# A change to a kernel

A Trainium2 kernel in raw Bass. Each change is traced through the code before it is run; then its result is given, and at the end why.

## The inputs

From the reference program:

~~~python
D_MODEL = 1024
BATCH = 1
SEQ = 128
DEPTH = 1
DEC_BATCH = 1
DEC_SEQ = 512
PAST_LEN = 256
GRID_W = 64
HEAD_DIM = 64
GROUP_W = D_MODEL // 4
D_MIX = 4 * GROUP_W
H_A = GROUP_W // HEAD_DIM
DK_A = HEAD_DIM
DV_A = HEAD_DIM
W_A = H_A * HEAD_DIM
H_B = GROUP_W // HEAD_DIM
DK_B = HEAD_DIM
DV_B = HEAD_DIM
W_B = H_B * HEAD_DIM
H_C = GROUP_W // HEAD_DIM
DK_C = HEAD_DIM
DV_C = HEAD_DIM
W_C = H_C * HEAD_DIM
W_D = GROUP_W
GDN_CONV = 5
HYENA_CONV = 3
HYENA_ORDER = 2
CHUNK = 64
HGRN_CHUNK = 16
POS_BANDS = 16
POS_DIM = 1 + 2 * POS_BANDS
FILTER_HIDDEN = 64
HYENA_TARGET = 1e-2
HYENA_FAST_DECAY = 0.3
HYENA_SLOW_DECAY = 1.5
N_EXPERTS = 64
TOP_K = 8
D_EXPERT = 128
D_SHARED = 128
ROUTED_SCALE = 2.5
EPS = 1e-6
IN_SIZES = (W_A, W_A, W_A, W_A, 2 * H_A, 2 * H_A,
            W_B, W_B, W_B, 2 * W_B,
            W_C, W_C, W_C, W_C, 2 * H_C, 2 * H_C,
            3 * W_D)
N_IN = 4 * W_A + 4 * H_A + 5 * W_B + 4 * W_C + 4 * H_C + 3 * W_D
~~~

The reference program's inputs, by name, type and shape:

~~~text
x_prompt: float32 [1, 128, 1024]
x_sample: float32 [1, 512, 1024]
c: float32 [1, 1024]
state_gdn: float32 [1, 1, 2, 4, 64, 64]
state_hgrn: float32 [1, 1, 2, 4, 64, 64]
state_mlstm_c: float32 [1, 1, 2, 4, 64, 64]
state_mlstm_n: float32 [1, 1, 2, 4, 64]
state_mlstm_m: float32 [1, 1, 2, 4]
c_ctx: float32 [1024]
norm1_g: float32 [1, 1024]
norm2_g: float32 [1, 1024]
w_mod: float32 [1, 1024, 6144]
b_mod: float32 [1, 6144]
w_in: float32 [1, 1024, 4128]
gdn_conv: float32 [1, 5, 768]
gdn_a_log: float32 [1, 2, 4]
gdn_dt_bias: float32 [1, 2, 4]
gdn_norm_g: float32 [1, 64]
hgrn_lb_logits: float32 [1, 2, 256]
hgrn_norm_g: float32 [1, 64]
mlstm_f_bias: float32 [1, 2, 4]
mlstm_norm_g: float32 [1, 64]
hyena_conv: float32 [1, 3, 768]
filt_w1: float32 [1, 33, 64]
filt_b1: float32 [1, 64]
filt_w2: float32 [1, 64, 64]
filt_b2: float32 [1, 64]
filt_w3: float32 [1, 64, 1024]
filt_freq: float32 [1, 64]
hyena_d: float32 [1, 2, 256]
w_out: float32 [1, 1024, 1024]
router_w: float32 [1, 1024, 64]
router_bias: float32 [1, 64]
exp_w_gate: float32 [1, 64, 1024, 128]
exp_w_up: float32 [1, 64, 1024, 128]
exp_w_down: float32 [1, 64, 128, 1024]
sh_w_gate: float32 [1, 1024, 128]
sh_w_up: float32 [1, 1024, 128]
sh_w_down: float32 [1, 128, 1024]
final_g: float32 [1024]
~~~

## The kernel

This version passes the check below. Parts that the changes do not touch are left out, as marked.

~~~python
import concourse.bass as bass
from concourse import mybir
from contextlib import ExitStack
import numpy as np
P = 128
D = 1024
KT = D // P
NT = 5
TOK = NT * P
SMP = 512
GW = 64
NE = 64
# ... lines 13 to 15 left out
LV = 7
EPS = 1e-6
# ... lines 18 to 23 left out
def shape_constants():
    a = np.arange(P)
    row, col = a[:, None], a[None, :]
    strict, run = np.zeros((P, 2, LV, P)), np.zeros((P, 2, LV + 1, P))
# ... lines 28 to 38 left out
    after = np.stack([row > col, row < col], 1)
    parts = dict(ident=np.eye(P), ones=np.ones((P, P)), blk=row // HD == col // HD, strict=strict,
                 run=run, big=big, after=after)
# ... lines 42 to 53 left out
    f5, i5 = dft(SMP)
# ... lines 55 to 79 left out
def trunk_program(nc, T):
# ... lines 81 to 90 left out
    with ctx:
# ... lines 92 to 101 left out
            def done(self, ins):
                self.n += 1
                ins.then_inc(self.sem, 1)
                self.eng.wait_ge(self.sem, self.n)
        PS = ctx.enter_context(nc.psum_tensor("PS", [P, 8, 512], F))
# ... lines 107 to 111 left out
        ident, ones, blk = at["ident"], at["ones"], at["blk"]
        strict = at["strict"].rearrange("p (d l n) -> p d l n", d=2, l=LV)
        run = at["run"].rearrange("p (d l n) -> p d l n", d=2, l=LV + 1)
        big = at["big"].rearrange("p (d n) -> p d n", d=2)
        after = at["after"].rearrange("p (d n) -> p d n", d=2)
        ARENA = 53200 - sum(CONST_W.values())
        arena = sb("arena", ARENA)
# ... lines 119 to 124 left out
        def part(start, words):
            return arena[:, start:start + words]
        x_at, y_at, r1_at, r2_at, r3_at = region(5120), region(5120), region(15360), region(19300), region(1500)
        par_at = region(ARENA - top[0])
        par_end = [par_at]
        def small(words):
            a = par_end[0]
            par_end[0] += words
            assert par_end[0] <= ARENA, par_end[0] - ARENA
            return part(a, words)
        xt = part(x_at, 5120).rearrange("p (t d) -> p t d", t=NT)
        yT = part(y_at, 5120).rearrange("p (k n) -> p k n", k=KT)
        hT = part(r1_at, 5120).rearrange("p (k n) -> p k n", k=KT)
        hTp = part(r1_at + 5120, 4096).rearrange("p (k n) -> p k n", k=KT)
        w_slot = [part(r1_at + 9216 + 2048 * i, 2048).rearrange("p (k n) -> p k n", k=KT) for i in range(3)]
        mod_slot = [part(r2_at + 8192 * i, 8192).rearrange("p (k n) -> p k n", k=KT) for i in range(2)]
        cond = small(16).rearrange("p (c k) -> p c k", c=2)
        scond = small(16).rearrange("p (k c) -> p k c", c=2)
        g1p, g2p = small(8), small(8)
        bmod = small(48).rearrange("p (j k) -> p j k", j=6)
        modT = small(96).rearrange("p (j k c) -> p j k c", j=6, k=KT)
        scl = small(16).rearrange("p (k c) -> p k c", c=2)
        sumsq, rstd = small(8), small(8)
# ... lines 148 to 155 left out
        PRE_W = SMP + P + 6
        CONV_W = PRE_W - 4
# ... lines 158 to 163 left out
        pre = keep(6 * PRE_W).rearrange("p (k n) -> p k n", k=6)
        qkT = keep(4 * TOK).rearrange("p (k n) -> p k n", k=4)
        vT = keep(2 * TOK).rearrange("p (k n) -> p k n", k=2)
        hqT = keep(2 * TOK).rearrange("p (k n) -> p k n", k=2)
        fgate = keep(NT * 512).rearrange("p (t n) -> p t n", t=NT)
        hv = keep(NT * MW).rearrange("p (t n) -> p t n", t=NT)
        mqkT = keep(4 * TOK).rearrange("p (k n) -> p k n", k=4)
        mv = keep(NT * 4 * 65).rearrange("p (t h n) -> p t h n", t=NT, h=4)
        hy = keep(4 * TOK).rearrange("p (k n) -> p k n", k=4)
# ... lines 173 to 185 stand in the diff
        w_in_sem = [sem(f"w_in{i}") for i in range(3)]
        small_in, proj_ready, proj_taken, pads_zero = sem("small_in"), sem("proj_ready"), sem("proj_taken"), sem("pads_zero")
# ... lines 188 to 195 stand in the diff
        rows_in, rows_T, rows_zero, taps_ready = sem("rows_in"), sem("rows_T"), sem("rows_zero"), sem("taps_ready")
        rows = part(r2_at + 16700, 768)
        tapsT = small(60).rearrange("p (k r) -> p k r", k=6)
        prm_raw, prm = small(24), small(24)
        lb_row = part(x_at, 512)
        lbn = small(8)
        silu_done, sq_done, l2_sum, l2_eps, l2_root, k_unit = (sem(n) for n in
            ("silu_done", "sq_done", "l2_sum", "l2_eps", "l2_root", "k_unit"))
        hy_conv, hy_out, tr_ready, tr_taken, prm_in = (sem(n) for n in
            ("hy_conv", "hy_out", "tr_ready", "tr_taken", "prm_in"))
        softin, softabs, softexp, softlog, scal_ready, scal_ps = (sem(n) for n in
            ("softin", "softabs", "softexp", "softlog", "scal_ready", "scal_ps"))
        spi = small(NT * 16).rearrange("p (t g h) -> p t g h", t=NT, g=4)
        spa = small(NT * 16).rearrange("p (t g h) -> p t g h", t=NT, g=4)
        beta = small(NT * 8).rearrange("p (t d h) -> p t d h", t=NT, d=2)
        gl = small(NT * 16).rearrange("p (d t w h) -> p d t w h", d=2, t=NT, w=2)
        cs = small(NT * 16).rearrange("p (d t w h) -> p d t w h", d=2, t=NT, w=2)
        tot = small(NT * 16).rearrange("p (d t w h) -> p d t w h", d=2, t=NT, w=2)
        egc = small(NT * 8).rearrange("p (d t h) -> p d t h", d=2, t=NT)
        beg = small(NT * 8).rearrange("p (d t h) -> p d t h", d=2, t=NT)
        cc = small(NT * 8).rearrange("p (d t h) -> p d t h", d=2, t=NT)
        nalog = small(8)
        scal_done, egc_done, alog_exp, beta_done, fo_done = (sem(n) for n in
            ("scal_done", "egc_done", "alog_exp", "beta_done", "fo_done"))
# ... lines 220 to 229 left out
        pool_area = {"u1": (r1_at + 8960, 6400), "u2": (x_at, 5120), "u3": (r3_at, 1500), "s": (r2_at, 3876)}
        used = {k: 0 for k in pool_area}
        def scratch(where, words):
            a, n = pool_area[where]
            used[where] += words
            assert used[where] <= n, (where, used[where])
            return part(a + used[where] - words, words)
        def heads(ap):
            return ap.rearrange("p (h n) -> p h n", h=4)
        gS = scratch("s", 4 * 2 * P).rearrange("p (s d pt n) -> p s d pt n", s=2, d=2, pt=2)
        hS = scratch("s", 4 * 2 * P).rearrange("p (s d pt n) -> p s d pt n", s=2, d=2, pt=2)
        mS = scratch("s", 4 * 260).rearrange("p (s d pt n) -> p s d pt n", s=2, d=2, pt=2)
        states_zero, states_in = sem("states_zero"), sem("states_in")
        gDG, gX, gDT, gMT = (heads(scratch("u1", 512)) for _ in range(4))
        gEGB = [heads(scratch("u1" if i == 0 else "u2", 512)) for i in range(2)]
        gMS = [heads(scratch("u1", 512)) for _ in range(2)]
        gT, gTT, gP, gBK = (heads(scratch("u1", 512)) for _ in range(4))
        gAT = [heads(scratch("u1" if i == 0 else "u2", 512)) for i in range(2)]
# ... lines 248 to 254 stand in the diff
        def kq_banks(b):
            return PS[:, b:b + 2, 0:256]
        def by_par(ap):
            return ap.rearrange("p (par pt) n -> p par (pt n)", par=2)
        mDC, mWD = (heads(scratch("u3", 512)) for _ in range(2))
        mWT, mX = heads(scratch("s", 512)), heads(scratch("u2", 512))
        mqd, mkw = (scratch("u2", 256).rearrange("p (pt n) -> p pt n", pt=2) for _ in range(2))
        mtmp = scratch("u3", 256)
        mst = small(16).rearrange("p (s d h) -> p s d h", s=2, d=2)
        m_raw = small(8)
        mmx, mmu, mden = small(4), small(4), small(4)
        mex = small(12).rearrange("p (k h) -> p k h", k=3)
# ... lines 267 to 270 left out
        hE = scratch("u1", 2 * (LV + 1) * P).rearrange("p (pt l n) -> p pt l n", pt=2, l=LV + 1)
        hQE = scratch("u1", 2 * (LV + 1) * P).rearrange("p (pt l n) -> p pt l n", pt=2, l=LV + 1)
        hKE = scratch("u1", 2 * LV * P).rearrange("p (pt l n) -> p pt l n", pt=2, l=LV)
        hAT = heads(scratch("u1", 512))
        hlt, hkt, hkT, hkd = (scratch("u2", 256) for _ in range(4))
        (h_lt, h_kt, h_x, h_kT, h_e, h_ek, h_kTs, h_qe, h_ke, h_kd, h_lvl, h_merge, h_o, h_st, h_otaken,
         h_staken) = (sem("h_" + n) for n in "lt kt x kT e ek kTs qe ke kd lvl merge o st otaken staken".split())
        norm_row = small(3 * HD).rearrange("p (m n) -> p m n", m=3)
        ho_ss = small(3 * 20)
        (n_in, n_sq, n_ss, n_root, n_on, n_tr, n_taken) = (sem("n_" + x) for x in "in sq ss root on tr taken".split())
        MIX = [0, 1, 2]
        sq_at = x_at + 3840
# ... lines 283 to 286 left out
        with nc.Block() as block:
            @block.sync
            def _(sp):
# ... lines 290 to 303 left out
                sp.dma_start(rows[5:8, :], T["hyena_conv"].rearrange("a t n -> (a t) n")).then_inc(rows_in, 16)
# ... lines 305 to 362 left out
            def _(pe):
# ... lines 364 to 375 left out
                for k in range(KT):
# ... lines 377 to 379 left out
                    for t in range(NT):
                        dst = PS[:, k % 2, t * P:(t + 1) * P] if t < 4 else PS[:, 2 + k % 2, 0:P]
                        mm = pe.transpose(dst, xt[:, t, k:D:KT], ident)
                    mm.then_inc(xT_ready, 1)
                pe.wait_ge(rows_in, 48)
# ... lines 385 to 390 stand in the diff
                    if i == 0:
                        if kind == "s":
                            pe.wait_ge(small_in, 32)
                        else:
                            s = slotted.index(g)
# ... lines 396 to 402 left out
                    if n >= 3:
                        pe.wait_ge(proj_taken, n - 2)
                    if kind == "f":
                        for k in range(KT):
                            pe.matmul(PS[:, b0, :], w[:, k, i * P:(i + 1) * P], hT[:, k, 0:SMP], start=(k == 0), stop=(k == KT - 1))
                        for k in range(KT):
                            mm = pe.matmul(PS[:, b1, 0:P], w[:, k, i * P:(i + 1) * P], hT[:, k, SMP:TOK],
                                           start=(k == 0), stop=(k == KT - 1))
                    else:
                        src = hTp if name in ("ib", "fb") and i < 4 else hT
                        if src is hTp:
                            pe.wait_ge(hTp_done, KT)
                        rhs = w_small if kind == "s" else w
                        for k in range(KT):
                            mm = pe.matmul(PS[:, b0, 0:rhs.shape[2]], src[:, k, i * P:(i + 1) * P], rhs[:, k, :],
                                           start=(k == 0), stop=(k == KT - 1))
                    mm.then_inc(proj_ready, 1)
                    if n in SUM_AFTER:
                        j = SUM_AFTER.index(n)
                        if j == 0:
                            pe.wait_ge(mod_taken, 2)
                        pe.wait_ge(mod2_mul, 2 * KT * (j + 1))
                        for m in range(KT):
                            for c in range(2):
# ... lines 427 to 465 stand in the diff
                    pe.matmul(PS[:, 0, :], ones, gDG.rearrange("p h n -> p (h n)"), start=True, stop=True).then_inc(g_row, 1)
                    for b, q in ((1, 2), (3, 0)):
                        for pt in range(2):
                            for par in range(2):
                                r = slice(HD * par, HD * par + HD)
                                mm = pe.matmul(PS[:, b + par, P * pt:P * pt + P], qkT[r, 2 + pt, c], qkT[r, q + pt, c],
                                               start=True, stop=True)
                    mm.then_inc(g_kq, 1)
                def mlstm_rows(u, n):
                    d, t, s = UNITS[u]
                    c = slice(t * P, (t + 1) * P)
                    if n == 0:
# ... lines 478 to 480 left out
                        pe.matmul(PS[:, 0, :], ones, mDC.rearrange("p h n -> p (h n)"), start=True, stop=True).then_inc(m_cb, 1)
                    elif n == 1:
                        for pt in range(2):
                            for par in range(2):
                                r = slice(HD * par, HD * par + HD)
# ... lines 486 to 488 left out
                    elif n == 2:
                        pe.wait_ge(m_dmu, u + 1)
                        pe.matmul(PS[:, 1, :], ones, mDC.rearrange("p h n -> p (h n)"), start=True, stop=True).then_inc(m_mb, 1)
                    elif n == 4:
# ... lines 493 to 504 left out
                        mm.then_inc(m_o, 1)
                    elif n == 5:
                        pe.wait_ge(m_kw, u + 1)
                        for pt in range(2):
                            mm = pe.matmul(PS[:, 0, 130 * pt:130 * pt + 130], mkw[:, pt, :],
                                           mv[:, t, 2 * pt:2 * pt + 2, :].rearrange("p h n -> p (h n)"), start=True, stop=True)
# ... lines 511 to 516 stand in the diff
                        if n > 0:
                            pe.wait_ge(g_tn, (LV - 1) * u + n)
                        elif u > 0:
                            pe.wait_ge(g_otaken, u)
                        for h in range(4):
                            mm = pe.matmul(PS[:, 5, P * h:P * h + P], gMS[n % 2][:, h, :], gT[:, h, :] if n else ident,
# ... lines 523 to 528 left out
                        elif u > 0:
# ... lines 530 to 534 left out
                        for h in range(4):
                            mm = pe.matmul(PS[:, 7, P * h:P * h + P], gP[:, h, :], gTT[:, h, :] if n else ident,
# ... lines 537 to 546 left out
                    for pt in range(2):
                        mm = pe.transpose(PS[:, 6, P * pt:P * pt + P], gwt[:, pt, :], ident)
# ... lines 549 to 616 left out
                for i, m in enumerate(MIX):
                    pe.wait_ge(n_on, i + 1)
                    for pt in range(2):
                        if i > 0:
                            pe.wait_ge(n_taken, 2 * (i - 1) + pt + 1)
                        for t in range(NT):
                            dst = PS[:, 2 * pt, t * P:(t + 1) * P] if t < 4 else PS[:, 2 * pt + 1, 0:P]
# ... lines 624 to 626 left out
            def _(dve):
# ... lines 628 to 633 left out
                dve.tensor_scalar(sumsq[:, 0:NT], sumsq[:, 0:NT], 1.0 / D, EPS, ALU.mult, ALU.add).then_inc(mean1, 1)
# ... lines 635 to 650 left out
                dve.tensor_copy(tapsT[:, :, :], PS[:, 5, 0:96].rearrange("p (k r) -> p k r", k=6)[:, :, 0:10]).then_inc(taps_ready, 1)
# ... lines 652 to 676 left out
                dve.wait_ge(proj_taken, 6)
                dve.wait_ge(taps_ready, 1)
                for tap in range(5):
                    for k in range(6):
                        src = pre[:, k, tap:tap + CONV_W]
# ... lines 682 to 692 left out
                dve.wait_ge(proj_taken, outputs_before(14))
                for g in range(2):
                    dve.tensor_tensor(spi[:, :, g, :], smt[:, :, g, :], spread(prm[:, 4 * g:4 * g + 4], 1, NT), ALU.add)
                    i = dve.tensor_tensor(spi[:, :, 2 + g, :], smt[:, :, 6 + g, :], spread(prm[:, 16 + 4 * g:20 + 4 * g], 1, NT), ALU.add)
                dve_order.done(i)
                dve.tensor_scalar(spi[:, :, 2:4, :], spi[:, :, 2:4, :], -1.0, None, ALU.mult).then_inc(softin, 1)
# ... lines 699 to 705 left out
                dve.wait_ge(softlog, 1)
                for d in range(2):
                    for w in range(2):
                        i = dve.scalar_tensor_tensor(out=gl[:, d, :, w, :], in0=spi[:, :, 2 * w + d, :], scalar=0.0,
                                                     in1=spa[:, :, 2 * w + d, :], op0=ALU.max, op1=ALU.add)
                dve_order.done(i)
                dve.wait_ge(alog_exp, 1)
                for d in range(2):
                    dve.tensor_scalar(gl[:, d, :, 1, :], gl[:, d, :, 1, :], -1.0, None, ALU.mult)
                    i = dve.scalar_tensor_tensor(out=gl[:, d, :, 0, :], in0=gl[:, d, :, 0, :], scalar=-1.0,
                                                 in1=spread(nalog[:, 4 * d:4 * d + 4], 1, NT), op0=ALU.mult, op1=ALU.mult)
                i.then_inc(scal_ready, 1)
                dve.wait_ge(scal_ps, 1)
                dve.tensor_copy(cs.rearrange("p d t w h -> p (d t w h)"), PS[:, 6, 0:80])
                dve.tensor_copy(tot.rearrange("p d t w h -> p (d t w h)"), PS[:, 6, 128:208]).then_inc(scal_done, 1)
                dve.wait_ge(scal_done, 1)
                dve.wait_ge(egc_done, 1)
                dve.wait_ge(beta_done, 1)
                for d in range(2):
# ... lines 725 to 753 stand in the diff
                dve.wait_ge(m_zero, 1)
                def gdn_diag(u):
                    d, t, s = UNITS[u]
                    dve.tensor_tensor(gDG, spread(ident, 1, 4), spread(cs[:, d, t, 0, :], 2, P), ALU.mult).then_inc(g_diag, 1)
                def gdn_decays(u):
                    d, t, s = UNITS[u]
                    gc, end = cs[:, d, t, 0, :], last_token(d)
# ... lines 761 to 764 left out
                    dve.tensor_tensor(gel, row[:, :, end:end + 1].rearrange("p h a -> p (h a)"), gc, ALU.subtract).then_inc(g_eld, 1)
# ... lines 766 to 768 left out
                def gdn_scores(u):
                    d, t, s = UNITS[u]
                    c = slice(t * P, (t + 1) * P)
# ... lines 772 to 776 left out
                    for par in range(2):
                        r = slice(HD * par, HD * par + HD)
                        i = dve.tensor_tensor(gqd[u % 2][r], qkT[r, 0:2, c], gEGB[u % 2][r, 2 * par:2 * par + 2, :], ALU.mult)
                    i.then_inc(g_qd, 1)
                def mlstm_c(u):
                    d, t, s = UNITS[u]
                    dve.tensor_tensor(mDC, spread(ident, 1, 4), spread(cc[:, d, t, :], 2, P), ALU.mult).then_inc(m_dc, 1)
                def mlstm_step(u, n):
                    d, t, s = UNITS[u]
                    c = slice(t * P, (t + 1) * P)
# ... lines 787 to 789 left out
                    if n == 1:
# ... lines 791 to 794 left out
                        dve.tensor_tensor(mDC, spread(ident, 1, 4), spread(mmu, 2, P), ALU.mult).then_inc(m_dmu, 1)
# ... lines 796 to 805 left out
                    elif n == 3:
                        dve.wait_ge(m_eq, u + 1)
                        dve.tensor_tensor(m0, tot[:, d, t, 1, :], row_end, ALU.add)
                        for par in range(2):
                            r = slice(HD * par, HD * par + HD)
# ... lines 811 to 815 left out
                    elif n == 5:
# ... lines 817 to 833 left out
                    elif n == 6:
                        dve.wait_ge(m_st, u + 1)
                        for pt in range(2):
                            for par in range(2):
                                r, n = slice(HD * par, HD * par + HD), 65 * par
                                i = dve.scalar_tensor_tensor(out=mS[r, s, d, pt, n:n + 65], in0=mS[r, s, d, pt, n:n + 65],
                                                             scalar=mex[r, 1, 2 * par + pt:2 * par + pt + 1],
# ... lines 841 to 850 stand in the diff
                    mlstm_c(u)
                    for n in range(LV):
                        dve.wait_ge(g_lv1, LV * u + n + 1)
                        dve.tensor_tensor(gP, heads(PS[:, 5, :]), spread(beta[:, t, d, :], 2, P), ALU.mult).then_inc(g_p, 1)
                        if n == 0:
                            dve.wait_ge(g_p, LV * u + 1)
                            dve.tensor_tensor(gT, spread(ident, 1, 4), gP, ALU.subtract).then_inc(g_tn, 1)
                            dve.wait_ge(g_lv2, LV * u + 1)
                            dve.tensor_tensor(gTT, spread(ident, 1, 4), heads(PS[:, 7, :]), ALU.subtract).then_inc(g_t, 1)
# ... lines 860 to 883 left out
                    for pt in range(2):
                        for par in range(2):
                            r, n = slice(HD * par, HD * par + HD), HD * par
# ... lines 887 to 890 left out
                for u, (d, t, s) in enumerate(UNITS):
# ... lines 892 to 898 left out
                    for r in range(LV + 1):
                        dve.wait_ge(h_lvl, (LV + 1) * u + r + 1)
                        b = 4 + 2 * (r % 2)
                        src = PS[:, b:b + 2, 0:256].rearrange("p par (pt n) -> p par pt n", pt=2)
                        if r == 0:
                            dve.tensor_tensor(A4, src, spread(spread(ident, 1, 2), 1, 2), ALU.mult).then_inc(h_merge, 1)
                        else:
                            dve.wait_ge(h_merge, (LV + 1) * u + r)
                            mask = strict[:, d, r - 1, :].bitcast(U32)
                            dve.copy_predicated(A4, spread(spread(mask, 1, 2), 1, 2), src).then_inc(h_merge, 1)
# ... lines 909 to 921 left out
                for i, m in enumerate(MIX):
# ... lines 923 to 930 left out
                    dve.tensor_scalar(ss, ss, 1.0 / HD, EPS, ALU.mult, ALU.add).then_inc(n_ss, 1)
# ... lines 932 to 935 left out
                    for pt in range(2):
# ... lines 937 to 939 left out
                        if m == 1:
                            dst = y[:, 0:SMP].rearrange("p (r w) -> p w r", w=GW)
                            src = PS[:, b, :].rearrange("p (w r) -> p w r", r=SMP // GW)
                        else:
                            dst, src = y[:, 0:SMP], PS[:, b, :]
                        dve.tensor_tensor(dst, dst, src, ALU.mult)
                        dve.tensor_tensor(y[:, SMP:TOK], y[:, SMP:TOK], PS[:, b + 1, 0:P], ALU.mult).then_inc(n_taken, 1)
            @block.scalar
            def _(act):
                act_order = Steps(act, "act_order1")
# ... lines 950 to 952 left out
                for t in range(NT):
                    i = act.activation(junk, xt[:, t, :], ACT.Square, accum_out=sumsq[:, t:t + 1])
                    if t < NT - 1:
                        act_order.done(i)
# ... lines 957 to 959 left out
                for k in range(KT):
                    act.wait_ge(xT_ready, k + 1)
                    act.wait_ge(scl_ready, 1)
                    act.activation(hT[:, k, SMP:TOK], PS[:, 2 + k % 2, 0:P], ACT.Identity, scale=scl[:, k, 1:2],
                                   bias=modT[:, 0, k, 1:2]).then_inc(hT_pro, 1)
                act.wait_ge(lb_work, 1)
                act.activation(lbt[0], lbt[1], ACT.Exp).then_inc(lb_e, 1)
                def leave(dst_s, dst_p, b0, func, scale=1.0):
                    act.activation(dst_s, PS[:, b0, :], func, scale=scale)
                    act.activation(dst_p, PS[:, b0 + 1, 0:P], func, scale=scale).then_inc(proj_taken, 1)
                PRO = slice(SMP + 2, SMP + 2 + P)
                def silu_qkv():
                    act.wait_ge(gdn_conv_read, 1)
                    act.activation(qkT[:, :, 0:SMP], cbuf[:, 0:4, 0:SMP], ACT.Silu).then_inc(silu_done, 1)
# ... lines 974 to 983 stand in the diff
                        if n == 0:
                            act.wait_ge(pads_zero, 3)
                        if name == "ud" and extra == 0 and i == 0:
                            silu_qkv()
                        leave(pre[:, j, 2:2 + SMP], pre[:, j, SMP + 4:SMP + 4 + P], b0, ACT.Copy)
                    elif name in GATE_AT:
                        j = GATE_AT[name] + i
                        leave(yT[:, j, 0:SMP], yT[:, j, SMP:TOK], b0, ACT.Silu if name == "ga" else ACT.Sigmoid)
                    elif name == "qb":
                        act.activation(hqT[:, i, 0:SMP].rearrange("p (w r) -> p w r", r=SMP // GW),
                                       PS[:, b0, :].rearrange("p (r w) -> p w r", w=GW), ACT.Copy)
                        act.activation(hqT[:, i, SMP:TOK], PS[:, b0 + 1, 0:P], ACT.Copy).then_inc(proj_taken, 1)
                    elif name in ("qc", "kc"):
                        j = i if name == "qc" else 2 + i
                        leave(mqkT[:, j, 0:SMP], mqkT[:, j, SMP:TOK], b0, ACT.Copy, 1.0 if name == "qc" else HD ** -0.5)
                    elif name == "ib":
                        act.activation(hv[:, i, :], PS[:, b0, 0:MW], ACT.Copy).then_inc(proj_taken, 1)
                    elif name == "fb":
                        act.activation(fgate[:, i, extra:extra + MW], PS[:, b0, 0:MW], ACT.Sigmoid).then_inc(proj_taken, 1)
                    elif name == "vc":
                        act.activation(mv[:, i, :, 0:HD], PS[:, b0, 0:MW].rearrange("p (h n) -> p h n", h=4),
                                       ACT.Copy).then_inc(proj_taken, 1)
                    else:
# ... lines 1007 to 1031 stand in the diff
                    if u >= 2:
                        act.wait_ge(g_staken, u - 1)
# ... lines 1034 to 1039 stand in the diff
                        act.wait_ge(m_kw, u)
                    act.activation(mex[:, :, :], mex[:, :, :], ACT.Exp).then_inc(m_ex, 1)
                    act.wait_ge(m_x, u + 1)
                    act.activation(mWD, mX, ACT.Exp, scale=-1.0).then_inc(m_wd, 1)
                    act.wait_ge(m_eqx, u + 1)
                    act.activation(mDC, mDC, ACT.Exp, scale=-1.0).then_inc(m_eq, 1)
                    act.wait_ge(g_uw, u + 1)
                    uw = PS[:, 5, :].rearrange("p (par pt n) -> p pt par n", par=2, pt=2)
                    act.activation(gU.rearrange("p pt (par n) -> p pt par n", par=2), uw[:, :, :, 0:HD], ACT.Copy)
                    act.activation(gwt.rearrange("p pt (par n) -> p pt par n", par=2), uw[:, :, :, HD:P], ACT.Copy,
                                   scale=-1.0).then_inc(g_wt, 1)
                    act.wait_ge(g_wTr, u + 1)
                    act.activation(gwT.rearrange("p pt n -> p (pt n)"), PS[:, 6, 0:256], ACT.Copy).then_inc(g_wT, 1)
                    if u + 1 < len(UNITS):
                        gdn_exps(u + 1)
                for u, (d, t, s) in enumerate(UNITS):
# ... lines 1056 to 1059 left out
                    act.activation(hlt, fgate[:, t, MW * d:MW * d + MW], ACT.Ln).then_inc(h_lt, 1)
# ... lines 1061 to 1065 left out
                    act.activation(hE.rearrange("p pt l n -> p (pt l n)"), PS[:, 0:4, :].rearrange("p b n -> p (b n)"),
                                   ACT.Exp).then_inc(h_e, 1)
                    act.activation(hkd, PS[:, 5, 0:256], ACT.Exp).then_inc(h_ek, 1)
                    act.wait_ge(h_kT, u + 1)
                    act.activation(hkT, PS[:, 4, 0:256], ACT.Copy).then_inc(h_kTs, 1)
                for i, m in enumerate(MIX):
# ... lines 1072 to 1075 left out
            def _(pool):
# ... lines 1077 to 1080 left out
                    pool.tensor_copy(hTp[:, k].rearrange("p (w r) -> p w r", r=SMP // GW),
                                     hT[:, k, 0:SMP].rearrange("p (r w) -> p w r", w=GW)).then_inc(hTp_done, 1)
                pool.wait_ge(mod_ready, 2)
                pool.memset(pre[:, :, 0:2], 0.0).then_inc(pads_zero, 1)
                pool.memset(pre[:, :, SMP + 2:SMP + 4], 0.0).then_inc(pads_zero, 1)
                pool.memset(pre[:, :, PRE_W - 2:PRE_W], 0.0).then_inc(pads_zero, 1)
# ... lines 1087 to 1093 stand in the diff
                    pool.wait_ge(m_ex, u + 1)
                    if u == 0:
                        pool.wait_ge(tr_taken, 2 * NT)
                    else:
                        pool.wait_ge(m_st, u)
                    kh = mh_tok[:, t, 0:MW].rearrange("p (pt par n) -> p par pt n", pt=2, par=2)
# ... lines 1100 to 1104 left out
                for u, (d, t, s) in enumerate(UNITS):
                    if u == 0:
                        pool.wait_ge(tr_taken, 5)
                        pool.wait_ge(scal_done, 1)
# ... lines 1109 to 1111 left out
                    kh = kv_tok[:, t, 0:MW].rearrange("p (pt par n) -> p par pt n", pt=2, par=2)
                    vh = kv_tok[:, t, MW:512].rearrange("p (pt par n) -> p par pt n", pt=2, par=2)
                    bkv = gBK.rearrange("p (par pt) n -> p par pt n", par=2)
                    bt = beta[:, t, d, :].rearrange("p (par pt) -> p par pt", par=2)
# ... lines 1116 to 1226 left out
        def scratch(words):
            taken[0] += words
            assert taken[0] <= r1_at + 8192
            return part(taken[0] - words, words)
# ... lines 1231 to 1254 left out
        f_x2, f_sq2, f_mn, f_rt, f_y, y_out = (sem("f2_" + n) for n in "x2 sq mn rt y out".split())
# ... lines 1256 to 1258 left out
        with nc.Block() as block:
            @block.sync
            def _(sp):
# ... lines 1262 to 1310 left out
                for t in range(NT):
                    sp.wait_ge(f_y, t + 1)
                    dst = T["y_sample"].rearrange("a (t p) d -> p (a t) d", p=P)[:, t] if t < 4 else T["y_prompt"][0]
                    sp.dma_start(dst, acc[:, t, :]).then_inc(y_out, 16)
                sp.wait_ge(y_out, 16 * NT)
            @block.tensor
            def _(pe):
                pe.wait_ge(f_in, 16 * 8)
                for i, (w, src, b) in enumerate(((fw1, feats, 0), (fw2, hid1, 2))):
# ... lines 1320 to 1322 left out
                    pe.matmul(PS[0:HD, b + 1, 0:P], w, src[:, SMP:TOK], start=True, stop=True).then_inc(f_1, 1)
# ... lines 1324 to 1407 left out
                for k in range(KT):
# ... lines 1409 to 1411 left out
                    for t in range(NT):
                        dst = PS[:, k % 2, t * P:(t + 1) * P] if t < 4 else PS[:, 2 + k % 2, 0:P]
# ... lines 1414 to 1444 left out
                pe.matmul(PS[:, 7, 0:NT * NE], ones, mask_all, start=True, stop=True).then_inc(m_cnt, 1)
# ... lines 1446 to 1455 left out
                pe.matmul(PS[0:1, 7, 0:P], ecol, ident, start=True, stop=True).then_inc(m_erow, 1)
# ... lines 1457 to 1499 left out
            def _(dve):
# ... lines 1501 to 1542 left out
                for o in range(2):
# ... lines 1544 to 1555 left out
                    for s in range(2):
                        dve.wait_ge(c_y, 2 * o + s + 1)
                        for pt in range(2):
# ... lines 1559 to 1564 left out
                            dst, x = (yT[:, 6 + pt, cols], yT[:, 6 + pt, cols]) if o else (z1[:, pt, cols], hy[:, 2 + pt, cols])
                            dve.tensor_tensor(dst, x, ctmp[:, cols], ALU.mult).then_inc(c_z1, 1)
# ... lines 1567 to 1578 left out
                for n, (g, c) in enumerate(GR):
# ... lines 1580 to 1582 left out
                    dst = gate_row[:, g, c, :].rearrange("p (q k) -> p k q", k=KT)
# ... lines 1584 to 1598 left out
                dve.tensor_scalar(sumsq[:, 0:NT], sumsq[:, 0:NT], 1.0 / D, EPS, ALU.mult, ALU.add).then_inc(n2_mean, 1)
# ... lines 1600 to 1703 left out
                for t in range(NT):
# ... lines 1705 to 1714 left out
                    dve.tensor_scalar(sumsq[:, t:t + 1], sumsq[:, t:t + 1], 1.0 / D, EPS, ALU.mult, ALU.add).then_inc(f_mn, 1)
# ... lines 1716 to 1720 left out
            def _(act):
                act_order = Steps(act, "act_order2")
# ... lines 1723 to 1727 left out
                for t in range(NT):
                    act.wait_ge(c_tr, t + 1)
                    act.activation(z1_tok[:, t, :], PS[:, t % 2, 0:256], ACT.Copy).then_inc(c_trt, 1)
# ... lines 1731 to 1738 left out
                for k in range(KT):
                    act.wait_ge(n2_tr, k + 1)
                    act.activation(h2T[:, k, SMP:TOK], PS[:, 2 + k % 2, 0:P], ACT.Identity, scale=scl2[:, k, 1:2],
                                   bias=modT[:, 3, k, 1:2]).then_inc(n2_p, 1)
                for t in range(NT):
                    act.wait_ge(r_ps, t + 1)
                    act.activation(score[:, t, :], PS[:, 4 + t % 4, 0:NE], ACT.Sigmoid).then_inc(r_sig, 1)
                for n in range(2 * NT):
                    t, half = n // 2, n % 2
                    act.wait_ge(b_ps, n + 1)
                    dst = h2[:, t, :].rearrange("p (q k) -> p k q", k=KT)[:, 4 * half:4 * half + 4, :]
                    act.activation(dst, PS[:, n % 4, :].rearrange("p (k q) -> p k q", k=4), ACT.Copy).then_inc(b_cp, 1)
# ... lines 1751 to 1753 left out
                act.activation(sup.rearrange("p (b n) -> p b n", b=2), PS[:, 2:4, 0:320], ACT.Copy).then_inc(s_up, 1)
                for n in range(2 * NT):
                    t, half = n // 2, n % 2
                    act.wait_ge(s_ps, n + 1)
                    act.activation(acc[:, t, 512 * half:512 * half + 512], PS[:, 4 + half, :], ACT.Copy).then_inc(s_acc, 1)
                def copy_xT(b, j):
                    act.wait_ge(e_tr, b + 1)
                    act.activation(xT[j % 2].rearrange("p (h k) n -> p h (k n)", h=2), PS[:, 0:2, :], ACT.Copy).then_inc(e_xT, 1)
# ... lines 1762 to 1849 left out
def kernel(**inputs):
# ... lines 1851 to 1854 left out
    for name in _IN:
        a = np.ascontiguousarray(inputs[name])
        arrays["in_" + name] = a
        T[name] = nc.dram_tensor("in_" + name, a.shape, mybir.dt.float32, kind="ExternalInput").ap()
    for name, a in zip(("masks", "dfts", "feats", "decay"), shape_constants()):
        arrays["const_" + name] = a
        T[name] = nc.dram_tensor("const_" + name, a.shape, mybir.dt.float32, kind="ExternalInput").ap()
    for name, shape in _OUT:
        T[name] = nc.dram_tensor("out_" + name, shape, mybir.dt.float32, kind="ExternalOutput").ap()
    arrays["const_index"] = index = token_numbers()
    T["index"] = nc.dram_tensor("const_index", index.shape, mybir.dt.float32, kind="ExternalInput").ap()
    T["h2_rows"] = nc.dram_tensor("h2_rows", (TOK, D), mybir.dt.float32).ap()
    T["y_rows"] = nc.dram_tensor("y_rows", ((TOK * TOPK // P + NE) * P, D), mybir.dt.float32).ap()
# ... lines 1868 to 1870 left out
~~~

## The check

Each version is built for the chip and then run in the instruction-level simulator with its race detector on. The run must end, and the outputs must be finite and agree with the reference within bounds. A version can fail by a data race, a semaphore race, a deadlock, NaN or inf, wrong values, a read of memory that it has not written, or a refusal by the build. The simulator fills memory that was never written with NaN and refuses most reads of bytes that still belong to an earlier tile. The race detector takes semaphore waits and drains, with what follows from them, as order. Queue order serves between TensorE's matmuls and transposes, except in the row-tile case below; on another engine it does not order a compute instruction's write after an earlier compute instruction's read, whatever the distance. It also counts as data races, when nothing orders them, two engines on one PSUM bank and 32-partition quadrant, reads included; two matmuls from different row tiles of one tiling mode into one bank and quadrant; and two Pool instructions in which different Q7 cores both read or both write the same 16 partitions, the cores being counted from each operand's start partition. A wait on an engine's compute instruction covers its earlier compute instructions. Most reads of SBUF or PSUM bytes last written under another tensor's name are refused, padding included.

## Change 1, to the kernel above

~~~diff
--- before.py
+++ after.py
@@ -173,13 +173,14 @@
         mod_chunk = [part(r2_at + 16700 + D * i, D) for i in range(2)]
         CHUNKS = 4 * KT
         mod_acc = [part(r2_at + 12836 + D * c, D) for c in range(2)]
-        SUM_AFTER = (5, 10, 16, 21)
+        SUM_AFTER = (7, 13, 19, 25)
         w_small = small(KT * 32).rearrange("p (k n) -> p k n", k=KT)
         smt = small(NT * 32).rearrange("p (t g h) -> p t g h", t=NT, g=8)
         GROUPS = [("qa", 0, "f"), ("ka", 0, "f"), ("va", 0, "f"), ("ga", 0, "f"), ("qb", 0, "f"), ("gb", 0, "f"),
                   ("ib", 0, "t"), ("fb", 0, "t"), ("fb", MW, "t"), ("qc", 0, "f"), ("kc", 0, "f"), ("oc", 0, "f"),
                   ("vc", 0, "t"), ("small", 0, "s"), ("ud", 0, "f"), ("ud", MW, "f"), ("ud", 2 * MW, "f")]
         OUTPUTS = [(g, i) for g, (_, _, kind) in enumerate(GROUPS) for i in range(2 if kind == "f" else NT)]
+        LAST = len(OUTPUTS) - 1
         slotted = [g for g, (_, _, kind) in enumerate(GROUPS) if kind != "s"]
         def outputs_before(g):
             return sum(1 for a, _ in OUTPUTS if a < g)
@@ -188,8 +189,8 @@
         gdn_conv_read = sem("gdn_conv_read")
         ones_col, dve_beg = sem("ones_col"), sem("dve_beg")
         cbuf = part(x_at, 6 * CONV_W).rearrange("p (k n) -> p k n", k=6)
-        sq = part(x_at, 4 * TOK)
-        rq = part(x_at + 4 * TOK, 4 * TOK)
+        sq = part(r1_at + 5120, 4 * TOK)
+        rq = sq
         o_tok = part(r1_at, 3 * NT * MW).rearrange("p (m t n) -> p m t n", m=3, t=NT)
         kv_tok = part(r1_at + 3840, NT * 512).rearrange("p (t n) -> p t n", t=NT)
         mh_tok = part(r1_at + 6400, NT * 512).rearrange("p (t n) -> p t n", t=NT)
@@ -248,7 +249,7 @@
         gvn, gU, gwt, gwT, gkd = (scratch("u1" if i == 0 else "u2", 256).rearrange("p (pt n) -> p pt n", pt=2)
                                   for i in range(5))
         gqd = [scratch("u2", 256).rearrange("p (pt n) -> p pt n", pt=2) for _ in range(2)]
-        gel = scratch("u2", 4)
+        gel = small(4)
         (g_tn, g_lvT, g_diag, g_row, g_egb, g_x, g_dt, g_kq, g_mt, g_at, g_ms, g_lv1, g_p, g_lv2, g_t, g_bk, g_uw, g_wt, g_wTr,
          g_wT, g_ws, g_vn, g_qd, g_eld, g_el, g_kd, g_o, g_st, g_otaken, g_staken) = (sem("g_" + n) for n in (
          "tn lvT diag row egb x dt kq mt at ms lv1 p lv2 t bk uw wt wTr wT ws vn qd eld el kd o st otaken staken").split())
@@ -385,6 +386,21 @@
                 for k in range(6):
                     mm = pe.transpose(PS[:, 5, 16 * k:16 * k + 10], rows[0:10, k * P:(k + 1) * P], ident[0:10, 0:10])
                 mm.then_inc(rows_T, 1)
+                def decay_sums():
+                    pe.wait_ge(scal_ready, 1)
+                    for d in range(2):
+                        pe.matmul(PS[:, 6, 40 * d:40 * d + 40], run[:, d, LV, :], gl[:, d].rearrange("p t w h -> p (t w h)"),
+                                  start=True, stop=True)
+                    pe.matmul(PS[:, 6, 128:208], ones, gl.rearrange("p d t w h -> p (d t w h)"),
+                              start=True, stop=True).then_inc(scal_ps, 1)
+                def l2_part(i):
+                    if i == 0:
+                        pe.wait_ge(sq_done, 1)
+                    elif i == 1:
+                        pe.wait_ge(scal_done, 1)
+                    else:
+                        pe.wait_ge(l2_eps, i - 1)
+                    pe.matmul(PS[:, 7 - i % 2, :], blk, sq[:, i * 512:(i + 1) * 512], start=True, stop=True).then_inc(l2_sum, 1)
                 for n, (g, i) in enumerate(OUTPUTS):
                     name, extra, kind = GROUPS[g]
                     b0, b1 = 2 * (n % 3), 2 * (n % 3) + 1
@@ -427,39 +443,39 @@
                                 a = 16 * j + 2 * m + c
                                 mm = pe.matmul(PS[:, 6, a:a + 1], mod_acc[c][:, m:D:KT], ones[:, 0:1], start=True, stop=True)
                         mm.then_inc(mod2_ready, 1)
+                    if n == LAST - 3:
+                        decay_sums()
+                        l2_part(0)
+                        l2_part(1)
+                    elif n == LAST - 2:
+                        l2_part(2)
+                        l2_part(3)
+                    elif n == LAST - 1:
+                        l2_part(4)
                 pe.wait_ge(proj_taken, len(OUTPUTS))
-                pe.wait_ge(scal_ready, 1)
-                for d in range(2):
-                    pe.matmul(PS[:, 6, 40 * d:40 * d + 40], run[:, d, LV, :], gl[:, d].rearrange("p t w h -> p (t w h)"),
-                              start=True, stop=True)
-                pe.matmul(PS[:, 6, 128:208], ones, gl.rearrange("p d t w h -> p (d t w h)"), start=True, stop=True).then_inc(scal_ps, 1)
-                pe.wait_ge(sq_done, 1)
-                for i in range(5):
-                    mm = pe.matmul(PS[:, i, :], blk, sq[:, i * 512:(i + 1) * 512], start=True, stop=True)
-                mm.then_inc(l2_sum, 1)
-                TR = [("kv", t) for t in range(NT)] + [("mh", t) for t in range(NT)]
-                for n, (what, t) in enumerate(TR):
+                def to_tokens(n):
                     if n == 0:
                         pe.wait_ge(k_unit, 1)
                         pe.wait_ge(silu_done, 4)
                     if n == NT:
                         pe.wait_ge(hy_out, 2)
-                    if n >= 4:
-                        pe.wait_ge(tr_taken, n - 3)
-                    c = slice(t * P, (t + 1) * P)
-                    four = (qkT[:, 2, c], qkT[:, 3, c], vT[:, 0, c], vT[:, 1, c]) if what == "kv" else \
+                    if n >= 3:
+                        pe.wait_ge(tr_taken, n - 2)
+                    c = slice((n % NT) * P, (n % NT + 1) * P)
+                    four = (qkT[:, 2, c], qkT[:, 3, c], vT[:, 0, c], vT[:, 1, c]) if n < NT else \
                            (mqkT[:, 2, c], mqkT[:, 3, c], hy[:, 0, c], hy[:, 1, c])
                     for j, src in enumerate(four):
-                        mm = pe.transpose(PS[:, n % 4, j * P:(j + 1) * P], src, ident)
+                        mm = pe.transpose(PS[:, 5 + n % 3, j * P:(j + 1) * P], src, ident)
                     mm.then_inc(tr_ready, 1)
+                for n in range(NT):
+                    to_tokens(n)
                 def gdn_head(u):
                     d, t, s = UNITS[u]
                     c = slice(t * P, (t + 1) * P)
                     pe.wait_ge(g_diag, u + 1)
                     if u == 0:
-                        pe.wait_ge(tr_taken, 2 * NT)
-                        pe.wait_ge(l2_eps, 1)
-                        pe.wait_ge(scal_done, 1)
+                        pe.wait_ge(k_unit, 1)
+                        pe.wait_ge(proj_taken, len(OUTPUTS))
                     else:
                         pe.wait_ge(m_otaken, u)
                         pe.wait_ge(m_staken, u)
@@ -511,6 +527,9 @@
                         mm.then_inc(m_st, 1)
                 pe.wait_ge(states_zero, 1)
                 gdn_head(0)
+                for n in range(NT, 2 * NT):
+                    to_tokens(n)
+                pe.wait_ge(tr_taken, 2 * NT)
                 for u, (d, t, s) in enumerate(UNITS):
                     for n in range(LV):
                         pe.wait_ge(g_ms, LV * u + n + 1)
@@ -725,29 +744,38 @@
                     dve.tensor_tensor(beg[:, d], egc[:, d], beta[:, :, d, :], ALU.mult)
                     i = dve.tensor_tensor(cc[:, d], smt[:, :, 4 + d, :], cs[:, d, :, 1, :], ALU.subtract)
                 i.then_inc(dve_beg, 1)
-                dve.wait_ge(l2_sum, 1)
-                for i5 in range(5):
-                    i = dve.tensor_scalar(rq[:, i5 * 512:(i5 + 1) * 512], PS[:, i5, :], EPS, None, ALU.add)
-                i.then_inc(l2_eps, 1)
+                def l2_take(i):
+                    dve.wait_ge(l2_sum, i + 1)
+                    dve.tensor_scalar(rq[:, i * 512:(i + 1) * 512], PS[:, 7 - i % 2, :], EPS, None, ALU.add).then_inc(l2_eps, 1)
+                def hyena_conv(k):
+                    dve.wait_ge(proj_taken, LAST - 5 + k + 1)
+                    dve.wait_ge(silu_done, 4)
+                    for tap in range(3):
+                        src = pre[:, k, tap + 1:tap + 1 + CONV_W]
+                        if tap == 0:
+                            i = dve.tensor_scalar(cbuf[:, k, :], src, tapsT[:, k, 5:6], None, ALU.mult)
+                        else:
+                            i = dve.scalar_tensor_tensor(out=cbuf[:, k, :], in0=src, scalar=tapsT[:, k, 5 + tap:6 + tap],
+                                                         in1=cbuf[:, k, :], op0=ALU.mult, op1=ALU.add)
+                        if tap < 2:
+                            dve_order.done(i)
+                    i.then_inc(hy_conv, 1)
+                l2_take(0)
+                l2_take(1)
+                hyena_conv(0)
+                l2_take(2)
+                l2_take(3)
+                hyena_conv(1)
+                l2_take(4)
+                hyena_conv(2)
                 dve.wait_ge(l2_root, 1)
                 dve_order.done(dve.reciprocal(rq, rq))
                 qk_flat = qkT.rearrange("p k n -> p (k n)")
                 dve.scalar_tensor_tensor(out=qk_flat[:, 0:2 * TOK], in0=qk_flat[:, 0:2 * TOK], scalar=HD ** -0.5,
                                          in1=rq[:, 0:2 * TOK], op0=ALU.mult, op1=ALU.mult)
                 dve.tensor_tensor(qk_flat[:, 2 * TOK:], qk_flat[:, 2 * TOK:], rq[:, 2 * TOK:], ALU.mult).then_inc(k_unit, 1)
-                dve.wait_ge(proj_taken, len(OUTPUTS))
-                dve.wait_ge(k_unit, 1)
-                for tap in range(3):
-                    for k in range(6):
-                        src = pre[:, k, tap + 1:tap + 1 + CONV_W]
-                        if tap == 0:
-                            i = dve.tensor_scalar(cbuf[:, k, :], src, tapsT[:, k, 5:6], None, ALU.mult)
-                        else:
-                            i = dve.scalar_tensor_tensor(out=cbuf[:, k, :], in0=src, scalar=tapsT[:, k, 5 + tap:6 + tap],
-                                                         in1=cbuf[:, k, :], op0=ALU.mult, op1=ALU.add)
-                    if tap < 2:
-                        dve_order.done(i)
-                i.then_inc(hy_conv, 1)
+                for k in range(3, 6):
+                    hyena_conv(k)
                 dve.wait_ge(m_in, 16)
                 dve_order.done(dve.tensor_copy(mst[:, 0].rearrange("p d (par pt) -> p d par pt", par=2),
                                                m_raw.rearrange("p (d pt par) -> p d par pt", d=2, pt=2)))
@@ -841,10 +869,10 @@
                                                              in1=PS[r, 0, 130 * pt + n:130 * pt + n + 65], op0=ALU.mult, op1=ALU.add)
                         i.then_inc(m_staken, 1)
                         dve.wait_ge(m_staken, u + 1)
-                dve.wait_ge(hy_out, 2)
                 dve.wait_ge(proj_ready, len(OUTPUTS))
                 gdn_diag(0)
                 gdn_decays(0)
+                dve.wait_ge(hy_out, 2)
                 gdn_scores(0)
                 for u, (d, t, s) in enumerate(UNITS):
                     end = last_token(d)
@@ -974,10 +1002,23 @@
                     act.activation(qkT[:, :, SMP:TOK], cbuf[:, 0:4, PRO], ACT.Silu).then_inc(silu_done, 1)
                     act.activation(vT[:, :, 0:SMP], cbuf[:, 4:6, 0:SMP], ACT.Silu).then_inc(silu_done, 1)
                     act.activation(vT[:, :, SMP:TOK], cbuf[:, 4:6, PRO], ACT.Silu).then_inc(silu_done, 1)
+                def decay_inputs():
+                    act.activation(beta[:, :, :, :], smt[:, :, 2:4, :], ACT.Sigmoid).then_inc(beta_done, 1)
+                    act.wait_ge(softin, 1)
+                    act_order.done(act.activation(spa[:, :, :, :], spi[:, :, :, :], ACT.Abs))
+                    act_order.done(act.activation(spa[:, :, :, :], spa[:, :, :, :], ACT.Exp, scale=-1.0))
+                    act.activation(nalog[:, :], prm[:, 8:16], ACT.Exp).then_inc(alog_exp, 1)
+                    act.activation(spa[:, :, :, :], spa[:, :, :, :], ACT.Ln, bias=1.0).then_inc(softlog, 1)
                 GATE_AT = dict(ga=0, gb=2, oc=4)
                 for n, (g, i) in enumerate(OUTPUTS):
                     name, extra, kind = GROUPS[g]
                     b0 = 2 * (n % 3)
+                    if n == LAST - 4:
+                        act.wait_ge(proj_taken, n)
+                        decay_inputs()
+                    elif n == LAST - 2:
+                        act.wait_ge(scal_done, 1)
+                        act.activation(egc[:, :, :, :], cs[:, :, :, 0, :], ACT.Exp).then_inc(egc_done, 1)
                     act.wait_ge(proj_ready, n + 1)
                     if name in ("qa", "ka", "va", "ud"):
                         j = {"qa": 0, "ka": 2, "va": 4, "ud": 2 * (extra // MW)}[name] + i
@@ -1007,25 +1048,19 @@
                         act.activation(smt[:, i].rearrange("p g (par pt) -> p g par pt", par=2),
                                        PS[:, b0, 0:32].rearrange("p (g pt par) -> p g par pt", pt=2, par=2),
                                        ACT.Copy).then_inc(proj_taken, 1)
-                act.activation(beta[:, :, :, :], smt[:, :, 2:4, :], ACT.Sigmoid).then_inc(beta_done, 1)
-                act.wait_ge(softin, 1)
-                act_order.done(act.activation(spa[:, :, :, :], spi[:, :, :, :], ACT.Abs))
-                act_order.done(act.activation(spa[:, :, :, :], spa[:, :, :, :], ACT.Exp, scale=-1.0))
-                act.activation(nalog[:, :], prm[:, 8:16], ACT.Exp).then_inc(alog_exp, 1)
-                act.activation(spa[:, :, :, :], spa[:, :, :, :], ACT.Ln, bias=1.0).then_inc(softlog, 1)
-                act.wait_ge(scal_done, 1)
-                act.activation(egc[:, :, :, :], cs[:, :, :, 0, :], ACT.Exp).then_inc(egc_done, 1)
-                act.wait_ge(l2_eps, 1)
+                act.wait_ge(l2_eps, 5)
                 act.activation(rq, rq, ACT.Sqrt).then_inc(l2_root, 1)
-                act.wait_ge(hy_conv, 1)
+                def take_tokens(n):
+                    dst = kv_tok[:, n, :] if n < NT else mh_tok[:, n - NT, :]
+                    act.wait_ge(tr_ready, n + 1)
+                    act.activation(dst, PS[:, 5 + n % 3, :], ACT.Copy).then_inc(tr_taken, 1)
+                for n in range(NT):
+                    take_tokens(n)
+                act.wait_ge(hy_conv, 6)
                 act.activation(hy[:, :, 0:SMP], cbuf[:, 0:4, 0:SMP], ACT.Copy)
                 act.activation(hy[:, :, SMP:TOK], cbuf[:, 0:4, PRO], ACT.Copy).then_inc(hy_out, 1)
                 act.activation(yT[:, 6:8, 0:SMP], cbuf[:, 4:6, 0:SMP], ACT.Copy)
                 act.activation(yT[:, 6:8, SMP:TOK], cbuf[:, 4:6, PRO], ACT.Copy).then_inc(hy_out, 1)
-                for n in range(2 * NT):
-                    dst = kv_tok[:, n, :] if n < NT else mh_tok[:, n - NT, :]
-                    act.wait_ge(tr_ready, n + 1)
-                    act.activation(dst, PS[:, n % 4, :], ACT.Copy).then_inc(tr_taken, 1)
                 def gdn_exps(u):
                     act.wait_ge(g_x, u + 1)
                     act.activation(gDT, gX, ACT.Exp, scale=-1.0).then_inc(g_dt, 1)
@@ -1034,6 +1069,8 @@
                     act.activation(gEGB[u % 2], heads(PS[:, 0, :]), ACT.Exp).then_inc(g_egb, 1)
                     act.activation(gel, gel, ACT.Exp).then_inc(g_el, 1)
                 gdn_exps(0)
+                for n in range(NT, 2 * NT):
+                    take_tokens(n)
                 for u in range(len(UNITS)):
                     act.wait_ge(m_sm, u + 1)
                     if u > 0:
@@ -1087,7 +1124,7 @@
                 pool.memset(mv[:, :, :, HD:HD + 1], 1.0).then_inc(ones_col, 1)
                 pool.wait_ge(silu_done, 2)
                 pool.tensor_tensor(sq, qkT.rearrange("p k n -> p (k n)"), qkT.rearrange("p k n -> p (k n)"), ALU.mult).then_inc(sq_done, 1)
-                pool.wait_ge(hy_conv, 1)
+                pool.wait_ge(hy_conv, 6)
                 pool.memset(part(r2_at, 3088), 0.0).then_inc(states_zero, 1)
                 pool.memset(mst[:, 1], 0.0).then_inc(m_zero, 1)
                 def mlstm_keys(u, t):
~~~

### Trace

1. The hunks in order.
- SUM_AFTER goes from (5, 10, 16, 21) to (7, 13, 19, 25); LAST is added.
- `sq` moves to r1_at+5120 and `rq` becomes `sq`.
- `gel` moves from u2 to `small(4)`.
- PE: `decay_sums` and `l2_part` run inside the projection loop on banks 6 and 7. `to_tokens` uses banks 5 to 7, five calls before and five after `gdn_head(0)`. `gdn_head(0)` drops three waits and gains `k_unit` and `proj_taken`.
- DVE: `l2_take` and `hyena_conv(k)` are interleaved, and the `hy_out` wait moves below `gdn_decays(0)`.
- ACT: `decay_inputs` runs at LAST-4, the `egc` step at LAST-2, and the token copies are split.
- Pool: the wait becomes `hy_conv` 6.

2. Counts. Six "f" groups give 12 outputs, ib/fb/fb 15 (27), qc/kc/oc 6 (33), vc 5 (38), small 5 (43), ud 6 (49). LAST = 48, `outputs_before(14)` = 43, and ud is n = 43..48. Projection banks are 2*(n%3) and the next, so 0 to 5 only. Banks 6 and 7 stay free for the added sums.

3. SUM_AFTER. PE waits `mod2_mul` 16*(j+1), then writes bank 6. The last sum now comes after n=25, still before n=45. PE progress through n=25 is fed by ACT's `proj_taken` and `hTp_done`, which the printed Pool code produces before its `mod_ready` wait. The lines that issue the mod chunks and weights are left out, so whether a chunk load could stand ahead of group 3's weights cannot be traced. No printed line shows a cycle.

4. Is the new `sq` place free? hTp occupies r1+5120..9216; `sq` is 2560 words, ending at 7680. hTp is read by ib and fb, n ≤ 26. Pool writes `sq` after `silu_done` 2. ACT raises that at n=43 after `proj_ready` 44, so those matmuls are complete. w_slot starts at r1+9216, clear of it. The suspicion closes.

5. Is `rq = sq` safe in place? `l2_part(i)` reads slice i. DVE overwrites slice i only after `l2_sum` i+1, and `l2_part(i+1)` reads another slice. ACT's Sqrt waits `l2_eps` 5, and reciprocal waits `l2_root`. Pool's earlier read of qkT is ordered before DVE's scaling by sq_done, l2_sum. Closed.

6. kv_tok (r1+3840..6400) and mh_tok (6400..8960) overlap rq and hT. ACT writes token tile 0 after `tr_ready` 1, and PE transposed after `k_unit` 1, which follows both DVE reads of rq. ACT has also waited for all 49 `proj_ready`, so hT reads are over. No overlap remains.

7. Does the new interleaving hang? At n=44 ACT waits `proj_taken` 44, its own count for n = 0..43, then `softin`. DVE needs only `proj_taken` 43 for that. PE at n=45 has already raised `proj_ready` 46 when it waits `scal_ready`, which needs `softlog` and `alog_exp` from `decay_inputs`. DVE copies after `scal_ps`, and `l2_part(0)` waits on Pool's `sq_done`, fed by silu at n=43. `l2_part(1)` waits `scal_done`.
ACT handles n=44 and 45, waits `scal_done`, and raises `egc_done`, so DVE reaches `l2_take(0)`. Lines 699 to 705 on DVE are left out and could hold another wait; nothing printed points to one.

8. Middle trips. n=46: PE waits `proj_taken` 44, then `l2_part(2)` waits `l2_eps` 1 and `l2_part(3)` waits 2. DVE takes 0 and 1, then `hyena_conv(0)` waits `proj_taken` 48-5+0+1 = 44, which is n=43 and plane 0. Takes 2 and 3 follow, and conv(1) waits 45. At n=47 `l2_part(4)` waits `l2_eps` 3. Conv(2) waits 46. n=48 needs `proj_taken` 46. ACT finishes 49, sees `l2_eps` 5 and raises `l2_root`. Conv(5) waits 49. No cycle.

9. Bank conflicts. Parts 0, 2, 4 use bank 7 and parts 1, 3 bank 6. Part 2 waits for take 0, part 3 for take 1, part 4 (`l2_eps` 3) for take 2. Part 1 waits `scal_done`, so DVE's copies of bank 6 are over. `decay_sums` itself writes bank 6 after `scal_ready`, as in the old order relative to DVE. Clean.

10. Token banks. Call n uses 5 + n%3. n=3 reuses bank 5 and needs `tr_taken` 1 = n-2; n=5 reuses bank 7 with 3; n=9 reuses bank 5 with 7. Bank 5 held a projection, covered by `proj_taken` 49. Banks 6 and 7 are released through `k_unit`, after every `l2_take`. PE waits `tr_taken` 10 before the unit loop writes banks 5 and 7.

11. `gdn_head(0)` writes bank 0 and banks 1 to 4. The wait on all 49 outputs clears them. par 0 and par 1 go to banks b and b+1, so different row tiles do not share a bank. The dropped `tr_taken` wait is harmless because tokens use 5 to 7. `l2_eps` and `scal_done` are implied: `k_unit` and `g_diag` come later on DVE.

12. Hyena conv. cbuf at x_at no longer shares bytes with rq, so the removed `k_unit` wait is not needed there. ACT's silu reads of cbuf are covered by `silu_done` 4. Each plane orders its taps by `dve_order.done`. ACT reads cbuf after `hy_conv` 6, and Pool clears the state area over `pre` after the same six. The old wait value 1 would have been too early, and both printed waiters were changed.
gdn_scores reads qkT scaled by DVE itself. Lines 772 to 776 are left out, but those scores come from `g_kq`, whose matmuls followed `k_unit`.

13. u2 lies over cbuf. What now runs before `hy_out`? `gdn_diag(0)` writes gDG in u1, over w_slot 0, after `proj_ready` 49. `gdn_decays(0)` prints only `gel`, now in small. gX and gDT are in u1. `gdn_scores(0)`, with gqd in u2, follows the `hy_out` wait. On ACT, `gdn_exps(0)` follows the hy copies.

14. Pool at u=0 waits `tr_taken` 5, which now precedes the hy copies. Its printed target gBK lies in u1. w_slot reads are over because ACT saw all projections. gkd is in u2, but its factor `gel` is ready only at `g_el`, raised by ACT after the hy copies; the exact wait is in lines left out. `mlstm_keys` waits `m_ex` and `tr_taken` 10. A race here would need Pool to write u2 without the decay factor.

15. Late circle. PE at `gdn_head(0)` waits `states_zero` (Pool, `hy_conv` 6) and `g_diag`. DVE reaches both without tokens 5 to 9. `gdn_decays(0)` takes row 0, ACT raises `hy_out`, runs `gdn_exps(0)` and then takes tokens 5 to 9, which PE issues after `hy_out` 2 and `tr_taken` 3. DVE's scores need only the exps and `g_kq`. It drains.

16. Space: `small` grows by 4 words and u2 shrinks by 4. The total has left-out terms, and growth is tiny. Operands: Pool touches SBUF only; PSUM reads are by ACT and DVE.

17. Weighing. No printed line gives a fault. The riskiest new access is Pool's and DVE's early unit-0 work over cbuf, closed by `dve.wait_ge(hy_out, 2)` before `gdn_scores(0)` and by ACT's order before `g_el`. The residue is the unseen chunk loading behind the moved SUM_AFTER and the unseen waits on DVE. The forecast is that the version passes.

Verdict before the run: it passes the check (chance of passing: 77 in 100).

### Result

The version passed the check.

## Why change 1 passed

A near version failed with a data race:

~~~text
RaceCondition: Single-core race (core 0)
WRITE(arena) without proper synchronization with prior op READ(arena) which is Activation instruction #107, but this WRITE is only synchronized with Activation instructions through #102.
Prior Instruction I-5601 : ACT Activation out=[dt.float32@arena_set+42808:[[48464, 128], [640, 4], [1, 128]]] in=[dt.float32@arena_set+514:[[48464, 128], [642, 4], [1, 128]], 0, 1, 0] func=ActivationFunctionType.Copy  update:S[hy_out]++1
[cut]
~~~

From that version to this one:

~~~diff
--- before.py
+++ after.py
@@ -250,5 +250,5 @@
                                   for i in range(5))
         gqd = [scratch("u2", 256).rearrange("p (pt n) -> p pt n", pt=2) for _ in range(2)]
-        gel = scratch("u2", 4)
+        gel = small(4)
         (g_tn, g_lvT, g_diag, g_row, g_egb, g_x, g_dt, g_kq, g_mt, g_at, g_ms, g_lv1, g_p, g_lv2, g_t, g_bk, g_uw, g_wt, g_wTr,
          g_wT, g_ws, g_vn, g_qd, g_eld, g_el, g_kd, g_o, g_st, g_otaken, g_staken) = (sem("g_" + n) for n in (
~~~

The tightest place is the span before DVE's `dve.wait_ge(hy_out, 2)`. The change puts `gdn_diag(0)` and `gdn_decays(0)` ahead of that wait, and scratch area u2 lies on `cbuf` at `x_at`.

In the near version `gel` came from `scratch("u2", 4)`. Before it u2 had handed out 512 + 512 + 4·256 + 2·256 = 2560 words, so `gel` took words 2560 to 2563. With CONV_W = 642, plane 3 of `cbuf` is words 1926 to 2567. ACT's second `hy` copy reads `cbuf[:, 0:4, PRO]`, which in plane 3 is words 2440 to 2567. The message's input, offset 514 with steps of 642, is that read, and its `update:S[hy_out]++1` confirms it.

The writer is not named in the printed part. The one-line repair, which moves `gel`, points to the `gel` subtract in `gdn_decays(0)`: it is the printed write of `gel` that no longer follows a `hy_out` wait. The message says that the write is covered only through Activation instruction #102 while the read is #107. In the kernel before the change, `dve.wait_ge(hy_out, 2)` stood before `gdn_decays(0)` and protected it.

`gel = small(4)` takes those words out of `cbuf`. `gdn_scores(0)`, which writes `gqd` in u2, still follows the wait. The deciding rule is the checker's as stated with the check: only semaphore waits and drains, with what follows from them, order two engines.

On a chip. No chip run of this version is shown, and a pass in the simulator leaves that open.

The trace in hindsight. The forecast was right. Step 13 decided it: it asked what runs before `hy_out` over `cbuf` and found only `gel`, "now in small". Recounted values hold: 49 outputs, waits 44 to 49 for the six planes, token banks 5 to 7. Step 12 placed the cleared state area over `pre`, whose placement is left out. Steps 3 and 7 left open the chunk loading and DVE's unseen waits; the run settles that neither hangs in the simulator. Step 14 guessed the wait before `gkd`, and step 13 relied on unprinted parts of `gdn_decays`; the run reports no race there.

To carry over. When a change moves work ahead of a wait that guarded a reused area, list every buffer the moved function writes, small ones included, and compare their word ranges with the reads that the wait used to cover.
